# A change to a kernel

A Trainium2 kernel in raw Bass. Each change is traced through the code before it is run; then its result is given, and at the end why.

## The inputs

From the reference program:

~~~python
D_MODEL = 1024
BATCH = 1
SEQ = 512
DEPTH = 2
DEC_BATCH = 1
DEC_SEQ = 32
PAST_LEN = 256
CHUNK = 64
N_META = 16
A_HEADS = 8
A_NOPE = 64
A_ROPE = 32
A_V = 64
A_LORA = 256
ROPE_THETA = 10000.0
B_QHEADS = 8
B_KVHEADS = 2
B_G = B_QHEADS // B_KVHEADS
B_HD = 64
B_WINDOW = 128
B_WCHUNKS = B_WINDOW // CHUNK
C_HEADS = 4
C_DK = 128
C_DV = 256
C_LOWRANK = 16
C_TAU = 16.0
C_BLOCK = 16
D_FF = 4 * D_MODEL
N_BRANCH = 3
Q_BLOCK = 128
EPS = 1e-6
NEG = -1e30
SPLITS = (A_HEADS * A_NOPE, A_HEADS * A_ROPE, A_LORA, A_ROPE,
          B_QHEADS * B_HD, B_KVHEADS * B_HD, B_KVHEADS * B_HD,
          C_HEADS * C_DK, C_HEADS * C_DK, C_HEADS * C_DV, C_LOWRANK, C_HEADS * C_DV,
          N_BRANCH * D_MODEL)
D_IN = sum(SPLITS)
kernel_name = 'hybrid_mla_swa_gla_stream_step'
_drawn_inputs = setup_inputs
def setup_inputs(seed: int = 0) -> dict:
    key = jax.random.key(seed)
    ks = iter(jax.random.split(key, 32))
    def nrm(shape, scale=1.0):
        return scale * jax.random.normal(next(ks), shape, jnp.float32)
    def gain(shape):
        return 1.0 + 0.05 * jax.random.normal(next(ks), shape, jnp.float32)
    win = min(B_WINDOW, PAST_LEN)
    return {
        'x_prompt': nrm((BATCH, SEQ, D_MODEL)),
        'x_sample': nrm((DEC_BATCH, DEC_SEQ, D_MODEL)),
        'cache_A_ckv': nrm((DEPTH, DEC_BATCH, PAST_LEN, A_LORA)),
        'cache_A_krope': nrm((DEPTH, DEC_BATCH, PAST_LEN, A_ROPE)),
        'cache_A_meta_ckv': nrm((DEPTH, DEC_BATCH, N_META, A_LORA)),
        'cache_A_meta_krope': nrm((DEPTH, DEC_BATCH, N_META, A_ROPE)),
        'cache_B_k': nrm((DEPTH, DEC_BATCH, win, B_KVHEADS, B_HD)),
        'cache_B_v': nrm((DEPTH, DEC_BATCH, win, B_KVHEADS, B_HD)),
        'cache_B_meta_k': nrm((DEPTH, DEC_BATCH, N_META, B_KVHEADS, B_HD)),
        'cache_B_meta_v': nrm((DEPTH, DEC_BATCH, N_META, B_KVHEADS, B_HD)),
        'state_C': nrm((DEPTH, DEC_BATCH, C_HEADS, C_DK, C_DV), 0.5),
        'meta_tokens': nrm((N_META, D_MODEL)),
        'g_pre_mix': gain((DEPTH, D_MODEL)),
        'w_in': nrm((DEPTH, D_MODEL, D_IN), D_MODEL ** -0.5),
        'g_kv': gain((DEPTH, A_LORA)),
        'w_uk': nrm((DEPTH, A_LORA, A_HEADS, A_NOPE), A_LORA ** -0.5),
        'w_uv': nrm((DEPTH, A_LORA, A_HEADS, A_V), A_LORA ** -0.5),
        'b_sinks': nrm((DEPTH, B_QHEADS), 0.5),
        'w_alpha': nrm((DEPTH, C_LOWRANK, C_HEADS * C_DK), C_LOWRANK ** -0.5),
        'b_alpha': nrm((DEPTH, C_HEADS * C_DK), 0.1),
        'g_gla': gain((DEPTH, C_DV)),
        'w_up_a': nrm((DEPTH, A_HEADS * A_V, D_MODEL), (A_HEADS * A_V) ** -0.5),
        'w_up_b': nrm((DEPTH, B_QHEADS * B_HD, D_MODEL), (B_QHEADS * B_HD) ** -0.5),
        'w_up_c': nrm((DEPTH, C_HEADS * C_DV, D_MODEL), (C_HEADS * C_DV) ** -0.5),
        'w_out': nrm((DEPTH, D_MODEL, D_MODEL), D_MODEL ** -0.5),
        'g_post_mix': gain((DEPTH, D_MODEL)),
        'g_pre_mlp': gain((DEPTH, D_MODEL)),
        'w_ff1': nrm((DEPTH, D_MODEL, D_FF), D_MODEL ** -0.5),
        'w_ff2': nrm((DEPTH, D_FF, D_MODEL), D_FF ** -0.5),
        'g_post_mlp': gain((DEPTH, D_MODEL)),
    }
def setup_inputs(seed=0):
    import zlib
    import numpy as np
    out = dict(_drawn_inputs(seed))
    spreads = {}
    factors = {'b_sinks': 8.0}
    for name, (base, spread) in spreads.items():
        noise = np.random.default_rng([zlib.crc32(name.encode()), seed]).standard_normal(out[name].shape)
        drawn = base * np.exp(spread * noise) if base else spread * noise
        out[name] = jnp.asarray(drawn.astype(out[name].dtype))
    for name, factor in factors.items():
        out[name] = (out[name] * factor).astype(out[name].dtype)
    return out
~~~

## The kernel

This version passes the check below. Parts that the changes do not touch are left out, as marked.

~~~python
import concourse.bass as bass
from concourse import mybir
from contextlib import ExitStack
import numpy as np
F32 = mybir.dt.float32
F32R = mybir.dt.float32r
ALU = mybir.AluOpType
ACT = mybir.ActivationFunctionType
AX = mybir.AxisListType
P = 128
D = 1024
KD = D // P
SEQ, META, DEC = 512, 16, 32
T = SEQ + META + DEC
HALF = T // 2
DEPTH = 2
CHUNK = 64
PAST = 256
LORA, KL = 256, 2
A_HEADS, A_NOPE, A_ROPE, A_V = 8, 64, 32, 64
B_HEADS, B_KV, B_HD = 8, 2, 64
B_G = B_HEADS // B_KV
WIN = 128
# ... lines 24 to 29 left out
META0, SAMP0 = SEQ, SEQ + META
MIXED = META + DEC
CKEYS = PAST + META
NBLK = T // BLK
K_META, K_FRAME = CKEYS + META + DEC, CKEYS + 2 * META + DEC
KCOLS = K_FRAME + SEQ
# ... lines 36 to 81 left out
        self.count = {e: 0 for e in ("pe", "act", "dve", "pool")}
        self.known = known
        self.seen = {}
    def done(self, engine, name=None):
        self.count[engine] += 1
        if name is not None:
            assert (engine, name) not in self.seen, name
            self.seen[engine, name] = self.count[engine]
        return 1
# ... lines 91 to 94 left out
def build(nc, io, known):
    st = Steps(known)
    ctx = ExitStack()
    with ctx:
# ... lines 99 to 110 left out
        row = 4 * T
# ... lines 112 to 143 left out
        def c_(name, rows=P):
            a, w = CONST[name]
            return const[0:rows, a:a + w]
# ... lines 147 to 151 left out
        def wt(name, shape, dt=F32, off=None):
# ... lines 153 to 157 left out
        kra, _ = wt("kra", [P, T])
        keep = wk["next"]
        state, _ = wt("state", [P, 8, C_DV])
        amat, _ = wt("amat", [P, T])
        ktok, _ = wt("ktok", [P, 6, 128])
        ebl = [wt(f"ebl{i}", [P, T])[0] for i in range(2)]
        cproj = [wt(f"cproj{i}", [P, 6, T])[0] for i in range(2)]
        kend, _ = wt("kend", [P, T])
        bcum = [wt(f"bcum{i}", [P, T])[0] for i in range(2)]
        zlog, _ = wt("zlog", [P, T])
        ztmp, _ = wt("ztmp", [P, T])
        lsig, _ = wt("lsig", [P, T])
        level, _ = wt("level", [P, 2 * SEQ + (SEQ + DEC) + 3 * T + HALF])
# ... lines 171 to 181 left out
        q_cat = at("q_cat", [P, A_HEADS, T], F32, keep)
        oa_raw = at("oa_raw", [P, 4, 2, T], F32, keep)[:, :, 0, :]
        oa_lo = at("oa_lo", [P, 4, 2, T], F32R, keep)[:, :, 0, :]
        oa_hi = at("oa_hi", [P, 4, 2, T], F32R, keep)[:, :, 1, :]
        wk["next"] = keep + 8 * row
        k_cat, k_off = wt("k_cat", [P, A_HEADS, KCOLS])
        qr = at("qr", [P, 2, T], F32, k_off + 6 * 4 * KCOLS)
        qcos = at("qcos", [P, T], F32, k_off + 4 * 4 * KCOLS)
        ckv, _ = wt("ckv", [P, KL, T])
        cct = at("cct", [P, KL, CKEYS], F32, r_x + 4 * row)
        va, _ = wt("va", [P, 4, 512])
        va_48, _ = wt("va_48", [P, 512])
        va_mix, va_cm = va_48[0:MIXED, :], va_48[64:64 + META, :]
        va_c, _ = wt("va_c", [P, 2, 512])
        p_off = wk["next"]
        prob = [wt(f"prob{i}", [P, 1056])[0] for i in range(2)]
# ... lines 198 to 200 left out
        ptf, _ = wt("ptf", [P, 2, 512])
        ptm, _ = wt("ptm", [META, 256])
        stat, _ = wt("stat", [P, 2, 24])
# ... lines 204 to 211 left out
        kb, _ = wt("kb", [P, T])
        vb, _ = wt("vb", [P, T])
        v_own, _ = wt("v_own", [P, 4, 128])
        v_prev, _ = wt("v_prev", [80, 3, 128])
        v_mix, _ = wt("v_mix", [MIXED, 128])
        kb_c, _ = wt("kb_c", [P, WIN + META])
        vb_c, _ = wt("vb_c", [P, 128])
        vb_cm, _ = wt("vb_cm", [META, 128])
        assert wk["next"] <= p_off, (wk["next"], p_off)
        dps = [ctx.enter_context(nc.psum_tensor(f"dense{i}", [P, 512], F32)) for i in range(2)]
        ps = ctx.enter_context(nc.psum_tensor("att", [P, 6, 512], F32))
        S0, S1, M_, T0, T1, O_ = range(6)
        PAIRS = [slice(0, 2), slice(3, 5)]
        pe_done, act_done, dve_done, pool_done = (sem(n) for n in ("pe_done", "act_done", "dve_done", "pool_done"))
# ... lines 226 to 276 left out
        TAIL, TAIL_SELF = {}, 2 * 128 + 4 * (META + DEC) // 2 + DEC // 2
# ... lines 278 to 343 left out
        def layer(l, block):
            H = (slice(0, HALF), slice(HALF, T))
            def A(e, n):
                return st.at(e, n)
# ... lines 348 to 383 left out
            def dense(k=1):
                for _ in range(k):
                    order.append(("dense", next(dn)))
# ... lines 387 to 423 left out
            order.append(("prep_a", "square"))
            dense()
            gla_steps((last, "v out"))
            order.append(("prep_a", 0))
            for steps in ((1, 2), (3, 4, 5), (10, 11), (6, 7), (8, 9, 12, 13)):
                dense()
# ... lines 430 to 440 stand in the diff
            order.append(("prep_b", 1))
            dense(2)
            jobs_b = [("b", kv, i) for kv in range(2) for i in range(5)]
            for j in range(len(jobs_b) + 2):
                order.append(("att", "b", j))
                dense()
# ... lines 447 to 459 left out
            JOBS = {"a": jobs, "b": jobs_b}
# ... lines 461 to 478 left out
            def sig_free(b, n):
                if b == "c":
                    return (dve_done, A("dve", f"evac {UIDX['up_c', n - 2]} 0 1")) if n >= 2 else (dve_done, A("dve", f"gla out {C_HEADS - 1} 1"))
# ... lines 482 to 496 stand in the diff
                sp.dma_start(par[:, :], io["par"][bass.ds(l, 1), :, :].rearrange("a p n -> (a p) n")).then_inc(par_loaded, 16)
                sp.wait_ge(rest_loaded, 16)
                sp.dma_start(w_alpha[96:112, :], io["w_alpha"][bass.ds(l, 1), :, :].rearrange("a p n -> (a p) n")).then_inc(par_loaded, 16)
                def load(slot, u):
                    sp.dma_start(wraw[slot][:, :], io["w"][bass.ds(l * NU + u, 1), :, :].rearrange("a p n -> (a p) n")
                                 ).then_inc(w_loaded[slot], 16)
                for u in range(WSLOTS, NU):
                    sp.wait_ge(pe_done, A("pe", f"dense {u - WSLOTS}"))
# ... lines 505 to 508 left out
                for n, slot in enumerate(AHEAD):
                    sp.wait_ge(pe_done, A("pe", f"dense {NU - WSLOTS + n}"))
# ... lines 511 to 516 left out
            def _(pe):
                first_use = set()
                def dense_unit(u):
                    kind, n = UNITS[u]
                    nout, kt = outs_of(kind)
# ... lines 522 to 579 left out
                def gla(h, s):
# ... lines 581 to 592 left out
                    if s == "p lev 0":
# ... lines 594 to 596 left out
                        for i, pair in enumerate(PAIR):
                            pe.wait_ge(dve_done, A("dve", f"gla lev {h} {i}"))
                            for n_, m in enumerate(pair):
                                e = level_of(m)
                                rows = 64 if m == 64 else P
                                for sb in range(4):
                                    c0 = 256 * n_ + 64 * sb
                                    late = halves_of(m, e[:, 128 * sb:128 * sb + 128])[1]
                                    mm = pe.matmul(ps[0:rows, PAIR_BANK[i], c0:c0 + 64].rearrange("p (g t) -> p g t", t=m),
                                                   e[:, 128 * sb:128 * sb + rows], late, start=(n_ == 0 and sb == 0), stop=True,
                                                   skip_group_check=True)
                            mm.then_inc(pe_done, st.done("pe", f"gla lev {h} {i}"))
                    if s == "p lev 1":
# ... lines 610 to 629 left out
                        for a, n in ((META0, META), (SAMP0, DEC)):
                            c0 = TAIL_SELF + a - META0
                            mm = pe.matmul(ps[0:n, O_, c0:c0 + n], kk[:, a:a + n], q[:, a:a + n], start=False, stop=True,
                                           skip_group_check=True)
# ... lines 634 to 666 left out
                    if s == "p o":
                        pe.wait_ge(dve_done, A("dve", f"gla state {h}"))
                        for vt in range(2):
                            for sb in range(6):
                                a, n = SUPER[sb]
                                if n == 128:
                                    dst = ps[:, (M_, O_)[vt], a:a + n]
                                else:
                                    dst = ps[:, T1, 48 * vt + a - SEQ:48 * vt + a - SEQ + n]
# ... lines 676 to 738 left out
                def scores(br, j):
                    _, t, i = JOBS[br][j]
                    if br == "a":
                        if j >= 1:
                            pe.wait_ge(dve_done, A("dve", f"a shift {j - 1}"))
                        if j == 0:
                            pe.wait_ge(k_spread, 16 * A_HEADS)
                            for e, name in PREP_A_OVER:
                                pe.wait_ge({"act": act_done, "dve": dve_done, "pool": pool_done}[e], A(e, name))
                        for a in range(2):
# ... lines 749 to 762 stand in the diff
                        else:
                            pe.wait_ge(act_done, A("act", "b vtok"))
                            pe.wait_ge(dve_done, A("dve", "b vtok"))
                            pe.wait_ge(dve_done, A("dve", f"evac {UIDX['qb', 3]} 0 1"))
                            pe.wait_ge(b_loaded, 48)
                        r64 = slice(64 * t, 64 * t + 64)
                        for g in range(B_G):
                            if i < 4:
                                c0 = 208 * (g % 2)
                                qc = slice(128 * i, 128 * i + 128)
                                parts = [(0, 192, kb[r64, 128 * i - 64:128 * i + 128])] if i > 0 else [(64, 128, kb[r64, qc])]
                                parts.append((192, META, kb[r64, META0:SAMP0]))
                                rows = P
                            else:
                                c0 = 192 * (g % 2)
                                qc = slice(META0, T)
                                parts = [(0, WIN + META, kb_c[r64, :]), (WIN + META, MIXED, kb[r64, META0:T])]
                                rows = MIXED
                            for n_, (o, w, key) in enumerate(parts):
                                mm = pe.matmul(ps[0:rows, S0 + g // 2, c0 + o:c0 + o + w], qb[r64, g, qc], key,
                                               start=(g % 2 == 0 and n_ == 0), stop=True, skip_group_check=True)
                    mm.then_inc(pe_done, st.done("pe", f"{br} scores {j}"))
                def turn(br, j):
                    _, t, i = JOBS[br][j]
                    pe.wait_ge(pool_done, A("pool", f"{br} prob {j}"))
                    if j >= 1:
# ... lines 789 to 807 stand in the diff
                                o = 0 if i > 0 else -64
                                c = slice(128 * g, 128 * g + 128)
                                if i > 0:
                                    pe.transpose(ps[0:64, T1, c], pb[:, g, 0:64], c_("ident"))
                                pe.transpose(ps[:, T0, c], pb[:, g, 64 + o:192 + o], c_("ident"))
                                mm = pe.matmul(ps[64:80, T1, c], pb[:, g, 192 + o:208 + o], c_("ident"), start=True, stop=True,
                                               skip_group_check=True)
                            else:
                                idn = const[0:MIXED, 0:MIXED]
                                c = slice(48 * g, 48 * g + 48)
                                pe.transpose(ps[:, T0, c], pb[0:MIXED, g, 0:WIN], idn)
                                pe.transpose(ps[0:MIXED, T1, c], pb[0:MIXED, g, 144:192], idn)
                                mm = pe.transpose(ps[0:META, M_, c], pb[0:MIXED, g, 128:144], idn)
                    mm.then_inc(pe_done, st.done("pe", f"{br} turn {j}"))
                def values(br, j):
                    _, t, i = JOBS[br][j]
                    pe.wait_ge(dve_done, A("dve", f"{br} turned {j}"))
# ... lines 825 to 843 stand in the diff
                            dst = ps[64 * t:64 * t + 64, O_, 0:512]
                            pe.matmul(dst, v_own[:, i, hc], ptf[:, 0, :], start=True, stop=False)
                            r = slice(0 if i > 0 else 64, 80)
                            mm = pe.matmul(dst, v_prev[r, max(i - 1, 0), hc], ptf[r, 1, :], start=False, stop=True)
                        else:
                            dst = ps[64 * t:64 * t + 64, O_, 0:192]
# ... lines 850 to 853 left out
                def prep_b(s):
                    if s == 0:
                        pe.wait_ge(act_done, A("act", f"evac {UIDX['vb', 0]} 0 1"))
                        pe.wait_ge(dve_done, A("dve", f"a o {len(jobs) - 1}"))
# ... lines 858 to 861 left out
                        for i in range(3):
                            pe.matmul(ps[64:80, T1, 128 * i:128 * i + 128], vb[:, META0:SAMP0], c_("ident"), start=True, stop=True,
                                      skip_group_check=True)
# ... lines 865 to 889 left out
            def _(act):
# ... lines 891 to 894 left out
                count = {"stored": 0}
# ... lines 896 to 902 left out
                def round_tile(dst, src, wait, name):
                    act.wait_ge(*wait)
                    act.activation(dst, src, ACT.Copy).then_inc(act_done, st.done("act", name))
                def link(ins, name=None):
                    ins.then_inc(act_done, st.done("act", name))
                    act.wait_ge(act_done, st.count["act"])
# ... lines 909 to 970 left out
                def square(u, hf, src):
# ... lines 972 to 974 left out
                    dst = sqsum if n == 0 else sqpart[n % 2]
# ... lines 976 to 1092 left out
                def prep_a(s):
# ... lines 1094 to 1130 left out
                    if s not in ("square", "load", 0) and prep_evac(s) == "act":
# ... lines 1132 to 1149 left out
                        else:
                            for i, (_, _, n, dst) in enumerate(VA_TILES[s - 10]):
                                act.activation(dst, ps[0:n, pair.start + i, :], ACT.Copy).then_inc(
                                    act_done, st.done("act", f"prep a {s}" if i == len(VA_TILES[s - 10]) - 1 else None))
                def att(br, j):
# ... lines 1155 to 1174 stand in the diff
                for step in order:
                    if step[0] == "dense":
                        evac(step[1])
                        after_evac(step[1])
# ... lines 1179 to 1190 left out
                    elif step[0] == "prep_b":
                        if step[1] == 0:
                            act.wait_ge(pe_done, A("pe", f"a values {len(jobs) - 1}"))
                            for dst, name in ((kb_c, "b_k"), (vb_c, "b_v"), (vb_cm, "b_vm")):
                                act.dma_start(dst[:, :], io[name][bass.ds(l, 1)].rearrange("a p n -> (a p) n")).then_inc(b_loaded, 16)
# ... lines 1196 to 1220 left out
            def _(dve):
                def link(ins, name=None):
                    ins.then_inc(dve_done, st.done("dve", name))
                    dve.wait_ge(dve_done, st.count["dve"])
# ... lines 1225 to 1232 left out
                def evac(u, outs=None):
# ... lines 1234 to 1243 left out
                    for o in (range(outs_of(kind)[0]) if outs is None else outs):
                        for hf in range(2):
# ... lines 1246 to 1248 left out
                            if kind.startswith("gate"):
                                dve.wait_ge(act_done, A("act", f"gate ln {u} {hf}"))
                                s = sig[:, n % 2, c]
                                ins = dve.scalar_tensor_tensor(s, src, 0.0, s, ALU.min, ALU.subtract)
# ... lines 1253 to 1278 left out
                            elif kind == "up_c":
# ... lines 1280 to 1282 left out
                                ins = dve.tensor_tensor(y[:, n, c], sig[:, n % 2, c], src, ALU.mult)
                            elif kind in ("up_a", "up_b"):
                                dve.wait_ge(act_done, A("act", f"sig {UIDX['gate_' + kind[-1], n + o]} {hf}"))
                                ins = dve.tensor_tensor(sig[:, o, c], sig[:, o, c], src, ALU.mult)
                            elif kind == "ff2":
# ... lines 1288 to 1292 left out
                                else:
                                    if hf == 0:
                                        dve.wait_ge(dve_done, A("dve", f"evac {UIDX['ff2', n - 8]} 0 1"))
                                    ins = dve.tensor_tensor(facc[:, m, c], facc[:, m, c], src, ALU.add)
# ... lines 1297 to 1338 left out
                def gla(h, s):
# ... lines 1340 to 1349 left out
                    if s.startswith("v lev"):
# ... lines 1351 to 1355 left out
                        for m in PAIR[i]:
                            for (e0, e1), (t0, t1) in spans_of(m):
# ... lines 1358 to 1361 left out
                                ins = dve.tensor_tensor(e_late, e_late, q_late, ALU.mult)
# ... lines 1363 to 1377 left out
                    if s.startswith("v amat"):
# ... lines 1379 to 1404 left out
                        else:
# ... lines 1406 to 1410 left out
                            for a, n in ((META0, META), (SAMP0, DEC)):
                                c0 = TAIL_SELF + a - META0
# ... lines 1413 to 1455 left out
                def prep_a(s):
# ... lines 1457 to 1482 left out
                    if s >= 4 and prep_evac(s) == "dve":
                        pair = prep_pair(s)
                        dve.wait_ge(pe_done, A("pe", f"prep a {s}"))
                        if s < 8:
                            if s == 7:
                                dve.wait_ge(act_done, A("act", "qraw 1"))
                            for a, r in ((0, slice(0, 64)), (1, slice(64, 128))):
# ... lines 1490 to 1492 left out
                                dve.tensor_copy(k_cat[0:64, h, CKEYS:K_META], ps[r, pair.start + 1, 256:256 + MIXED]).then_inc(dve_done, st.done("dve"))
                                dve.tensor_copy(k_cat[0:64, h, K_META:K_FRAME], ps[r, pair.start + 1, 256:256 + META]
                                                ).then_inc(dve_done, st.done("dve", f"prep a {s}" if a == 1 else None))
                        elif s < 10:
                            for a, r in ((0, slice(0, 64)), (1, slice(64, 128))):
                                h = 4 * (s - 8) + a
                                dve.tensor_copy(k_cat[0:64, h:h + 3:2, 0:CKEYS], ps[r, pair, 0:CKEYS]
                                                ).then_inc(dve_done, st.done("dve", f"prep a {s}" if a == 1 else None))
                        else:
                            for i, (_, _, n, dst) in enumerate(VA_TILES[s - 10]):
                                dve.tensor_copy(dst, ps[0:n, pair.start + i, :]).then_inc(dve_done, st.done("dve", f"prep a {s}" if i == len(VA_TILES[s - 10]) - 1 else None))
                def att(br, j, up):
# ... lines 1505 to 1511 stand in the diff
                        sm = stat[0:rows, j % 2, :]
                        dve.wait_ge(pe_done, A("pe", f"{br} scores {j}"))
                        if j >= 2:
                            dve.wait_ge(pe_done, A("pe", f"{br} turn {j - 2}"))
                            dve.wait_ge(pool_done, A("pool", f"{br} prob {j - 2}"))
                        elif br == "b":
                            dve.wait_ge(pe_done, A("pe", f"a turn {len(jobs) - 1}"))
                        if br == "a" and i < 4:
                            nf = 128 * (i + 1)
                            c0 = nf if i == 3 else META + nf
                            link(dve.memset(ps[0:CHUNK, S0:S1 + 1, c0 - CHUNK:c0], NEG))
                        if br == "a" and i < 3:
# ... lines 1524 to 1530 stand in the diff
                            dve.tensor_reduce(sm[:, 0:2], ps[:, S0:S1 + 1, 0:nf], AX.X, ALU.max).then_inc(dve_done, st.done("dve"))
                            link(dve.tensor_reduce(sm[:, 2:4], mt, AX.X, ALU.max))
                            link(dve.tensor_tensor(sm[:, 4:6], sm[:, 0:2], sm[:, 2:4], ALU.max))
# ... lines 1534 to 1548 stand in the diff
                                    dist = c_("dist")[:, 208 - nk:208]
                                else:
                                    src = ps[0:rows, S0 + g // 2, 192 * (g % 2):192 * (g % 2) + 192]
                                    dist = c_("dist_s", rows)
                                slope = 2.0 ** -(4 * t + g + 1)
                                dve.scalar_tensor_tensor(pb[0:rows, g, 0:nk], dist, -slope / B_SCALE, src, ALU.mult, ALU.add
                                                         ).then_inc(dve_done, st.done("dve", f"b bias {j}" if g == 3 else None))
                            link(dve.tensor_scalar(pb[0:rows, :, nk], p_("sinks", 4 * t, 4, rows), 1.0 / B_SCALE, None, ALU.mult))
# ... lines 1557 to 1563 stand in the diff
                        jj = j - 1
                        _, t, i = JOBS[br][jj]
                        if jj >= 1:
# ... lines 1567 to 1580 stand in the diff
                            dve.tensor_copy(ptf[r, 1, :], ps[r, T1, :]).then_inc(dve_done, st.done("dve", f"b turned {jj}"))
                        else:
                            dve.tensor_copy(ptf[:, 0, 0:192], ps[:, T0, 0:192]).then_inc(dve_done, st.done("dve"))
                            dve.tensor_copy(ptf[0:MIXED, 1, 0:192], ps[0:MIXED, T1, 0:192]).then_inc(dve_done, st.done("dve"))
                            dve.tensor_copy(ptm[:, 0:192], ps[0:META, M_, 0:192]).then_inc(dve_done, st.done("dve", f"b turned {jj}"))
                    if j >= 2:
                        jj = j - 2
                        _, t, i = JOBS[br][jj]
                        dve.wait_ge(pe_done, A("pe", f"{br} values {jj}"))
# ... lines 1590 to 1595 stand in the diff
                            dve.tensor_copy(ob_raw[r, :, qc], ps[r, O_, 0:4 * w].rearrange("p (g n) -> p g n", g=4)
# ... lines 1597 to 1605 stand in the diff
                        evac(step[1], [1] if early else None)
                    elif step[0] == "norm":
                        norm(step[1])
                    elif step[0] == "tokens":
# ... lines 1610 to 1614 left out
                    elif step[0] == "prep_b":
                        if step[1] == 1:
                            dve.wait_ge(pe_done, A("pe", "b vtok"))
                            dve.tensor_copy(v_prev[:, :, :].rearrange("p a n -> p (a n)"), ps[0:80, T1, 0:384]).then_inc(dve_done, st.done("dve"))
                            dve.tensor_copy(v_mix[:, :], ps[0:MIXED, M_, 0:128]).then_inc(dve_done, st.done("dve", "b vtok"))
# ... lines 1620 to 1623 left out
                    elif step[0] == "split_y":
                        for k in Y_SPLIT[step[1]]:
                            if lo_engine("y", k) == "dve":
                                dve.wait_ge(act_done, A("act", f"y hi {k}"))
# ... lines 1628 to 1630 left out
            def _(pool):
                def link(ins, name=None):
                    ins.then_inc(pool_done, st.done("pool", name))
                    pool.wait_ge(pool_done, st.count["pool"])
# ... lines 1635 to 1667 left out
                def gla(h, s):
# ... lines 1669 to 1673 left out
                    if s.startswith("v arg"):
# ... lines 1675 to 1678 left out
                        for m in PAIR[i]:
                            for (e0, e1), (t0, t1) in spans_of(m):
# ... lines 1681 to 1683 left out
                                pool.tensor_tensor(e_first, ref, b_first, ALU.subtract).then_inc(pool_done, st.done("pool"))
                                ins = pool.tensor_tensor(e_late, b_late, ref, ALU.subtract)
                                done = m == PAIR[i][1] and t1 in (SEQ if m == 32 else T,)
                                ins.then_inc(pool_done, st.done("pool", f"gla arg {h} {i}" if done else None))
                    if s == "v end":
                        if h > 0:
                            pool.wait_ge(pe_done, A("pe", f"gla ktok {h - 1} 1"))
                        for a, w, b in ((0, 128, 4), (META0, META, 1), (SAMP0, DEC, 1)):
                            src = bc[:, a:a + w * b].rearrange("p (b t) -> p b t", b=b)
                            pool.tensor_tensor(kend[:, a:a + w * b].rearrange("p (b t) -> p b t", b=b),
                                               src[:, :, w - 1:w].to_broadcast([P, b, w]), src, ALU.subtract
                                               ).then_inc(pool_done, st.done("pool", f"gla kend {h}" if a == SAMP0 else None))
                def att(br, j):
# ... lines 1697 to 1711 stand in the diff
                        lo_tile(ob_lo[:, :, BLOCKS[i]], ob_raw[:, :, BLOCKS[i]], ob_hi[:, :, BLOCKS[i]], f"ob lo {i}", f"ob hi {i}")
                for step in order:
                    if step[0] == "dense":
                        evac(step[1])
# ... lines 1716 to 1746 left out
def shape_constants():
    c = np.zeros((P, NCONST), np.float32)
    def put(name, value, rows=P):
# ... lines 1750 to 1778 left out
    seen = (k // CHUNK <= q // CHUNK) & (k // CHUNK > q // CHUNK - WIN // CHUNK)
# ... lines 1780 to 1812 left out
        elif kind in ("up_a", "up_b"):
# ... lines 1814 to 1843 left out
    two = range(DEPTH)
# ... lines 1845 to 1870 left out
    _, known = program(None)
    nc, _ = program(known)
# ... lines 1873 to 1883 left out
~~~

## The check

Each version is built for the chip and then run in the instruction-level simulator with its race detector on. The run must end, and the outputs must be finite and agree with the reference within bounds. A version can fail by a data race, a semaphore race, a deadlock, NaN or inf, wrong values, a read of memory that it has not written, or a refusal by the build. The simulator fills memory that was never written with NaN and refuses most reads of bytes that still belong to an earlier tile. The race detector takes semaphore waits and drains, with what follows from them, as order. Queue order serves between TensorE's matmuls and transposes, except in the row-tile case below; on another engine it does not order a compute instruction's write after an earlier compute instruction's read, whatever the distance. It also counts as data races, when nothing orders them, two engines on one PSUM bank and 32-partition quadrant, reads included; two matmuls from different row tiles of one tiling mode into one bank and quadrant; and two Pool instructions in which different Q7 cores both read or both write the same 16 partitions, the cores being counted from each operand's start partition. A wait on an engine's compute instruction covers its earlier compute instructions. Most reads of SBUF or PSUM bytes last written under another tensor's name are refused, padding included.

## Change 1, to the kernel above

~~~diff
--- before.py
+++ after.py
@@ -430,11 +430,10 @@
                 if steps[0] == 1:
                     gla_steps((last, "v oc"))
                 order += [("prep_a", s) for s in steps]
-            jobs = [("a", t, i) for t in range(4) for i in range(5)]
+            jobs = [("a", t, i) for t in range(4) for i in range(4)]
             for j in range(len(jobs) + 2):
                 order.append(("att", "a", j))
-                if j not in (5, 10, 15, 21):
-                    dense()
+                dense()
             dense(2)
             order.append(("prep_b", 0))
             dense(2)
@@ -482,15 +481,17 @@
                 if b == "a" and n < 2:
                     return dve_done, A("dve", f"evac {UIDX['up_c', n + 6]} 0 1")
                 return pool_done, A("pool", f"y a {n + 6}" if n < 2 else f"y {b} {n - 2}")
+            def tiles_of(br, i):
+                return (0, 4) if br == "a" and i == 0 else (i,)
             def key_count(br, i):
                 if br == "a":
                     return 128 * (i + 1) + META if i < 4 else 320
                 return (144 if i == 0 else 208) if i < 4 else 192
-            def prob_view(br, j):
-                _, t, i = JOBS[br][j]
+            def prob_view(br, j, i):
                 nk = key_count(br, i)
                 if br == "a":
-                    return prob[j % 2][:, 0:2 * nk].rearrange("p (a n) -> p a n", a=2)
+                    c0 = 2 * key_count("a", 0) if i == 4 else 0
+                    return prob[j % 2][:, c0:c0 + 2 * nk].rearrange("p (a n) -> p a n", a=2)
                 return prob[j % 2][:, 0:4 * (nk + 1)].rearrange("p (a n) -> p a n", a=4)
             @block.sync
             def _(sp):
@@ -749,14 +750,14 @@
                             h = 2 * t + a
                             if i < 3:
                                 mm = pe.matmul(ps[:, S0 + a, 0:META + 128 * (i + 1)], q_cat[:, h, 128 * i:128 * i + 128],
-                                               k_cat[:, h, K_META:K_FRAME + 128 * (i + 1)], start=True, stop=True)
-                            elif i == 3:
+                                               k_cat[:, h, K_META:K_FRAME + 128 * (i + 1)], start=True, stop=True, skip_group_check=True)
+                            else:
                                 pe.matmul(ps[:, S0 + a, 0:SEQ], q_cat[:, h, 384:SEQ], k_cat[:, h, K_FRAME:KCOLS], start=True, stop=True)
                                 mm = pe.matmul(ps[:, M_, META * a:META * a + META], q_cat[:, h, 384:SEQ], k_cat[:, h, K_META:K_FRAME],
                                                start=(a == 0), stop=True, skip_group_check=True)
-                            else:
-                                mm = pe.matmul(ps[0:MIXED, S0 + a, 0:K_META], q_cat[:, h, META0:T], k_cat[:, h, 0:K_META],
-                                               start=True, stop=True)
+                            if i == 0:
+                                mm = pe.matmul(ps[0:MIXED, S0 + a, 144:144 + K_META], q_cat[:, h, META0:T], k_cat[:, h, 0:K_META],
+                                               start=False, stop=True, skip_group_check=True)
                     else:
                         if j >= 1:
                             pe.wait_ge(dve_done, A("dve", f"b bias {j - 1}"))
@@ -789,19 +790,19 @@
                         pe.wait_ge(dve_done, A("dve", f"{br} turned {j - 1}"))
                     if j >= 2:
                         pe.wait_ge(dve_done, A("dve", f"{br} o {j - 2}"))
-                    pb = prob_view(br, j)
+                    pb = prob_view(br, j, i)
                     if br == "a":
                         for a in range(2):
-                            if i < 4:
-                                for kt in range(i + 1):
-                                    pe.transpose(ps[:, T0 + a, 128 * kt:128 * kt + 128], pb[:, a, META + 128 * kt:META + 128 * kt + 128],
-                                                 c_("ident"))
-                                mm = pe.transpose(ps[0:META, O_, 256 + 128 * a:384 + 128 * a],
-                                                  pb[:, a, 0:META], c_("ident"))
-                            else:
+                            for kt in range(i + 1):
+                                pe.transpose(ps[:, T0 + a, 128 * kt:128 * kt + 128], pb[:, a, META + 128 * kt:META + 128 * kt + 128],
+                                             c_("ident"))
+                            mm = pe.transpose(ps[0:META, O_, 256 + 128 * a:384 + 128 * a],
+                                              pb[:, a, 0:META], c_("ident"))
+                            if i == 0:
+                                pm = prob_view(br, j, 4)
                                 idn = const[0:MIXED, 0:MIXED]
                                 for n_, (c0, w) in enumerate(((0, 128), (128, 128), (CKEYS, MIXED), (PAST, META))):
-                                    mm = pe.transpose(ps[0:w, T0 + a, 48 * n_:48 * n_ + 48], pb[0:MIXED, a, c0:c0 + w], idn)
+                                    mm = pe.transpose(ps[0:w, T0 + a, 128 + 48 * n_:176 + 48 * n_], pm[0:MIXED, a, c0:c0 + w], idn)
                     else:
                         for g in range(B_G):
                             if i < 4:
@@ -825,19 +826,20 @@
                     if j >= 1:
                         pe.wait_ge(dve_done, A("dve", f"{br} o {j - 1}"))
                     if br == "a":
-                        w = 128 if i < 4 else MIXED
-                        if i < 4:
-                            parts = [(va[:, kt, :], lambda a, kt=kt: ptf[:, a, 128 * kt:128 * kt + 128]) for kt in range(i + 1)]
-                            parts.append((va_mix[0:META, :], lambda a: ptm[:, 128 * a:128 * a + 128]))
-                        else:
-                            parts = [(va_c[:, 0, :], lambda a: ptf[:, a, 0:48]), (va_c[:, 1, :], lambda a: ptf[:, a, 48:96]),
-                                     (va_mix[:, :], lambda a: ptf[0:MIXED, a, 96:144]),
-                                     (va_cm[:, :], lambda a: ptf[64:64 + META, a, 144:192])]
-                        for n_, (v, pt) in enumerate(parts):
-                            for a in range(2):
-                                hc = slice(64 * (2 * t + a), 64 * (2 * t + a) + 64)
-                                mm = pe.matmul(ps[64 * a:64 * a + 64, O_, 0:w], v[:, hc], pt(a),
-                                               start=(n_ == 0), stop=(n_ == len(parts) - 1))
+                        for tile in tiles_of(br, i):
+                            c = slice(0, 128) if tile < 4 else slice(128, 128 + MIXED)
+                            if tile < 4:
+                                parts = [(va[:, kt, :], lambda a, kt=kt: ptf[:, a, 128 * kt:128 * kt + 128]) for kt in range(i + 1)]
+                                parts.append((va_mix[0:META, :], lambda a: ptm[:, 128 * a:128 * a + 128]))
+                            else:
+                                parts = [(va_c[:, 0, :], lambda a: ptf[:, a, 128:176]), (va_c[:, 1, :], lambda a: ptf[:, a, 176:224]),
+                                         (va_mix[:, :], lambda a: ptf[0:MIXED, a, 224:272]),
+                                         (va_cm[:, :], lambda a: ptf[64:64 + META, a, 272:320])]
+                            for n_, (v, pt) in enumerate(parts):
+                                for a in range(2):
+                                    hc = slice(64 * (2 * t + a), 64 * (2 * t + a) + 64)
+                                    mm = pe.matmul(ps[64 * a:64 * a + 64, O_, c], v[:, hc], pt(a),
+                                                   start=(n_ == 0), stop=(n_ == len(parts) - 1), skip_group_check=True)
                     else:
                         hc = slice(64 * t, 64 * t + 64)
                         if i < 4:
@@ -1155,20 +1157,21 @@
                     n = len(JOBS[br])
                     if j < n:
                         _, t, i = JOBS[br][j]
-                        pb = prob_view(br, j)
-                        nk = key_count(br, i)
-                        rows = P if i < 4 else MIXED
-                        act.wait_ge(dve_done, A("dve", f"{br} shift {j}"))
                         k = 2 if br == "a" else 4
-                        w = nk if br == "a" else nk + 1
                         sc = A_SCALE if br == "a" else B_SCALE
-                        for a in range(k):
-                            act.activation(pb[0:rows, a, 0:w], pb[0:rows, a, 0:w], ACT.Exp, scale=sc,
-                                           accum_out=stat[0:rows, j % 2, 8 + a:9 + a]
-                                           ).then_inc(act_done, st.done("act", f"{br} exp {j}" if a == k - 1 else None))
-                    if br == "a" and j >= 6 and (j - 6) % 5 == 0:
-                        t = (j - 6) // 5
-                        round_tile(oa_hi[:, t, :], oa_raw[:, t, :], (dve_done, A("dve", f"a o {5 * t + 4}")), f"oa hi {t}")
+                        for tile in tiles_of(br, i):
+                            act.wait_ge(dve_done, A("dve", f"{br} shift {j} {tile}"))
+                            pb = prob_view(br, j, tile)
+                            w = pb.shape[2]
+                            rows = P if tile < 4 else MIXED
+                            s0 = 10 if br == "a" and tile == 4 else 8
+                            for a in range(k):
+                                act.activation(pb[0:rows, a, 0:w], pb[0:rows, a, 0:w], ACT.Exp, scale=sc,
+                                               accum_out=stat[0:rows, j % 2, s0 + a:s0 + a + 1]
+                                               ).then_inc(act_done, st.done("act", f"{br} exp {j} {tile}" if a == k - 1 else None))
+                    if br == "a" and j >= 5 and (j - 5) % 4 == 0:
+                        t = (j - 5) // 4
+                        round_tile(oa_hi[:, t, :], oa_raw[:, t, :], (dve_done, A("dve", f"a o {4 * t + 3}")), f"oa hi {t}")
                     if br == "b" and j >= 7:
                         i = j - 7
                         round_tile(ob_hi[:, :, BLOCKS[i]], ob_raw[:, :, BLOCKS[i]], (dve_done, A("dve", f"b o {j - 2}")), f"ob hi {i}")
@@ -1505,7 +1508,7 @@
                     n = len(JOBS[br])
                     if j < n:
                         _, t, i = JOBS[br][j]
-                        pb = prob_view(br, j)
+                        pb = prob_view(br, j, i)
                         nk = key_count(br, i)
                         k = 2 if br == "a" else 4
                         rows = P if i < 4 else MIXED
@@ -1524,7 +1527,9 @@
                             link(dve.tensor_reduce(sm[:, 4:6], ps[:, S0:S1 + 1, 0:nk], AX.X, ALU.max))
                             mx = sm[:, 4:6].rearrange("p (a n) -> p a n", n=1)
                             dve.tensor_tensor(pb[:, :, :], ps[:, S0:S1 + 1, 0:nk], mx.to_broadcast([P, 2, nk]), ALU.subtract
-                                              ).then_inc(dve_done, st.done("dve", f"a shift {j}"))
+                                              ).then_inc(dve_done, st.done("dve", f"a shift {j} {i}"))
+                            if i > 0:
+                                st.seen["dve", f"a shift {j}"] = st.count["dve"]
                         elif br == "a" and i == 3:
                             nf = nk - META
                             mt = ps[0:rows, M_, 0:32].rearrange("p (a n) -> p a n", a=2)
@@ -1534,15 +1539,19 @@
                             mx = sm[:, 4:6].rearrange("p (a n) -> p a n", n=1)
                             dve.tensor_tensor(pb[:, :, META:nk], ps[:, S0:S1 + 1, 0:nf], mx.to_broadcast([P, 2, nf]), ALU.subtract).then_inc(dve_done, st.done("dve"))
                             dve.tensor_tensor(pb[:, :, 0:META], mt, mx.to_broadcast([P, 2, META]), ALU.subtract
-                                              ).then_inc(dve_done, st.done("dve", f"a shift {j}"))
-                        elif br == "a":
+                                              ).then_inc(dve_done, st.done("dve", f"a shift {j} {i}"))
+                            st.seen["dve", f"a shift {j}"] = st.count["dve"]
+                        if br == "a" and i == 0:
+                            pb = prob_view(br, j, 4)
+                            rows = MIXED
+                            sm = stat[0:rows, j % 2, :]
                             ms = c_("mask_s", MIXED).rearrange("p (a n) -> p a n", a=1).to_broadcast([MIXED, 2, 320])
-                            link(dve.tensor_tensor(pb[0:rows, :, :], ps[0:rows, S0:S1 + 1, 0:320], ms, ALU.add))
-                            link(dve.tensor_reduce(sm[:, 4:6], pb[0:rows, :, :], AX.X, ALU.max))
-                            mx = sm[:, 4:6].rearrange("p (a n) -> p a n", n=1)
+                            link(dve.tensor_tensor(pb[0:rows, :, :], ps[0:rows, S0:S1 + 1, 144:464], ms, ALU.add), f"a shift {j}")
+                            link(dve.tensor_reduce(sm[:, 6:8], pb[0:rows, :, :], AX.X, ALU.max))
+                            mx = sm[:, 6:8].rearrange("p (a n) -> p a n", n=1)
                             dve.tensor_tensor(pb[0:rows, :, :], pb[0:rows, :, :], mx.to_broadcast([rows, 2, 320]), ALU.subtract
-                                              ).then_inc(dve_done, st.done("dve", f"a shift {j}"))
-                        else:
+                                              ).then_inc(dve_done, st.done("dve", f"a shift {j} 4"))
+                        elif br == "b":
                             for g in range(4):
                                 if i < 4:
                                     src = ps[:, S0 + g // 2, 208 * (g % 2) + 208 - nk:208 * (g % 2) + 208]
@@ -1557,7 +1566,7 @@
                             link(dve.tensor_reduce(sm[:, 4:8], pb[0:rows, :, :], AX.X, ALU.max))
                             mx = sm[:, 4:8].rearrange("p (a n) -> p a n", n=1)
                             dve.tensor_tensor(pb[0:rows, :, :], pb[0:rows, :, :], mx.to_broadcast([rows, 4, nk + 1]), ALU.subtract
-                                              ).then_inc(dve_done, st.done("dve", f"b shift {j}"))
+                                              ).then_inc(dve_done, st.done("dve", f"b shift {j} {i}"))
                     if up is not None:
                         evac(up, [0])
                     if 1 <= j <= n:
@@ -1567,14 +1576,12 @@
                             dve.wait_ge(pe_done, A("pe", f"{br} values {jj - 1}"))
                         dve.wait_ge(pe_done, A("pe", f"{br} turn {jj}"))
                         if br == "a":
-                            if i < 4:
-                                nf = 128 * (i + 1)
-                                dve.tensor_copy(ptf[:, :, 0:nf], ps[:, T0:T1 + 1, 0:nf]).then_inc(dve_done, st.done("dve"))
-                                dve.tensor_copy(ptm[:, 0:256], ps[0:META, O_, 256:512]).then_inc(dve_done, st.done("dve", f"a turned {jj}"))
-                            else:
-                                dve.tensor_copy(ptf[:, :, 0:96], ps[:, T0:T1 + 1, 0:96]).then_inc(dve_done, st.done("dve"))
-                                dve.tensor_copy(ptf[0:MIXED, :, 96:144], ps[0:MIXED, T0:T1 + 1, 96:144]).then_inc(dve_done, st.done("dve"))
-                                dve.tensor_copy(ptf[64:64 + META, :, 144:192], ps[0:META, T0:T1 + 1, 144:192]).then_inc(dve_done, st.done("dve", f"a turned {jj}"))
+                            nf = 224 if i == 0 else 128 * (i + 1)
+                            dve.tensor_copy(ptf[:, :, 0:nf], ps[:, T0:T1 + 1, 0:nf]).then_inc(dve_done, st.done("dve"))
+                            if i == 0:
+                                dve.tensor_copy(ptf[0:MIXED, :, 224:272], ps[0:MIXED, T0:T1 + 1, 224:272]).then_inc(dve_done, st.done("dve"))
+                                dve.tensor_copy(ptf[64:64 + META, :, 272:320], ps[0:META, T0:T1 + 1, 272:320]).then_inc(dve_done, st.done("dve"))
+                            dve.tensor_copy(ptm[:, 0:256], ps[0:META, O_, 256:512]).then_inc(dve_done, st.done("dve", f"a turned {jj}"))
                         elif i < 4:
                             dve.tensor_copy(ptf[:, 0, :], ps[:, T0, :]).then_inc(dve_done, st.done("dve"))
                             r = slice(0 if i > 0 else 64, 80)
@@ -1590,6 +1597,8 @@
                         qc = slice(128 * i, 128 * i + 128) if i < 4 else slice(META0, T)
                         w = 128 if i < 4 else MIXED
                         if br == "a":
+                            if i == 0:
+                                dve.tensor_copy(oa_raw[:, t, META0:T], ps[:, O_, 128:128 + MIXED]).then_inc(dve_done, st.done("dve"))
                             dve.tensor_copy(oa_raw[:, t, qc], ps[:, O_, 0:w]).then_inc(dve_done, st.done("dve", f"a o {jj}"))
                         else:
                             r = slice(64 * t, 64 * t + 64)
@@ -1597,9 +1606,13 @@
                                             ).then_inc(dve_done, st.done("dve", f"b o {jj}"))
                     if j < n:
                         k = 2 if br == "a" else 4
-                        sm = stat[0:P if JOBS[br][j][2] < 4 else MIXED, j % 2, :]
-                        dve.wait_ge(act_done, A("act", f"{br} exp {j}"))
-                        dve.reciprocal(sm[:, 12:12 + k], sm[:, 8:8 + k]).then_inc(dve_done, st.done("dve", f"{br} rsum {j}"))
+                        i = JOBS[br][j][2]
+                        for tile in tiles_of(br, i):
+                            s0 = 2 if br == "a" and tile == 4 else 0
+                            sm = stat[0:P if tile < 4 else MIXED, j % 2, :]
+                            dve.wait_ge(act_done, A("act", f"{br} exp {j} {tile}"))
+                            dve.reciprocal(sm[:, 12 + s0:12 + s0 + k], sm[:, 8 + s0:8 + s0 + k]
+                                           ).then_inc(dve_done, st.done("dve", f"{br} rsum {j} {tile}"))
                 for at_step, step in enumerate(order):
                     if step[0] == "dense":
                         early = order[at_step - 1][0] == "att" and UNITS[step[1]][0] in ("up_a", "up_b")
@@ -1697,15 +1710,18 @@
                     n = len(JOBS[br])
                     if j < n:
                         _, t, i = JOBS[br][j]
-                        pb = prob_view(br, j)
                         k = 2 if br == "a" else 4
-                        rows = P if i < 4 else MIXED
-                        w = pb.shape[2]
-                        pool.wait_ge(dve_done, A("dve", f"{br} rsum {j}"))
-                        rs = stat[0:rows, j % 2, 12:12 + k].rearrange("p (a n) -> p a n", n=1).to_broadcast([rows, k, w])
-                        pool.tensor_tensor(pb[0:rows, :, :], pb[0:rows, :, :], rs, ALU.mult).then_inc(pool_done, st.done("pool", f"{br} prob {j}"))
-                    if br == "a" and j >= 6 and (j - 6) % 5 == 0:
-                        t = (j - 6) // 5
+                        for tile in tiles_of(br, i):
+                            pool.wait_ge(dve_done, A("dve", f"{br} rsum {j} {tile}"))
+                            pb = prob_view(br, j, tile)
+                            w = pb.shape[2]
+                            rows = P if tile < 4 else MIXED
+                            s0 = 14 if br == "a" and tile == 4 else 12
+                            rs = stat[0:rows, j % 2, s0:s0 + k].rearrange("p (a n) -> p a n", n=1).to_broadcast([rows, k, w])
+                            pool.tensor_tensor(pb[0:rows, :, :], pb[0:rows, :, :], rs, ALU.mult
+                                               ).then_inc(pool_done, st.done("pool", f"{br} prob {j}" if tile == tiles_of(br, i)[-1] else None))
+                    if br == "a" and j >= 5 and (j - 5) % 4 == 0:
+                        t = (j - 5) // 4
                         lo_tile(oa_lo[:, t, :], oa_raw[:, t, :], oa_hi[:, t, :], f"oa lo {t}", f"oa hi {t}")
                     if br == "b" and j >= 7:
                         i = j - 7
~~~

### Trace

1. Hunks in order.
- `jobs`: branch a drops from 20 jobs to 16; `dense()` follows every att step.
- `tiles_of`, `prob_view(br, j, i)`: job i=0 carries tiles 0 and 4; tile 4 sits at column 288 of `prob[j % 2]`.
- `scores`: mixed scores go to banks S0/S1, columns 144:464, `start=False`.
- `turn`: mixed transposes go to T0/T1, columns 128:320.
- `values`: mixed output goes to O_, columns 128:176.
- ACT `att`: Exp per tile, `stat` 8:10 or 10:12; `oa hi` every 4 steps.
- DVE `att`: new names `shift {j} {tile}`; mixed max in `stat` 6:8; `ptf` copies to column 320; extra `oa_raw` copy; reciprocal per tile.
- Pool `att`: one multiply per tile, `stat` 12:14 or 14:16; `oa lo` every 4 steps.

2. Does the `dense()` count hold? Before: `range(22)` less 4 skipped is 18. After: `range(18)` is 18. `next(dn)` is consumed equally.

3. Do dense units move ahead of their inputs? Let d0 to d17 be the units in the loop. Before, `oa hi t` came at j = 6, 11, 16, 21, after 5, 9, 13, 17 units (j=0..4 give 5, j=5 none), with d17 at j=20, so 18 for the last. After, j = 5, 9, 13, 17 follow 5, 9, 13, 17 units, and d17 follows j=17. The `oa hi` steps come no later relative to the units. The last `a o 15` is emitted at j=17 (jj=15), and ACT waits for `a o {4*3+3}` = 15 in the same step. The unit list itself is left out.

4. Shapes of `prob`. Tile 0: nk=144, columns 0:288. Tile 4: c0=288, 288+640=928, within 1056. Tile 3: 2·528=1056. The views for tiles 0 and 4 are disjoint.

5. Scores, j=0. `ps[:, S0 + a, 0:144]` has `start=True`, then `ps[0:48, S0 + a, 144:464]` has `start=False`; K_META = 272+16+32 = 320, and 464 ≤ 512. Does the second matmul add onto stale data? The Trainium skill, "PSUM — Partial Sum Buffer", states that a first matmul clears the written bits of the whole bank on the quadrants it writes, and that a later matmul overwrites where the bit is clear. The first covers 128 partitions and sets only columns 0:144, so the second overwrites. Both contract over 128 rows, so no row tile differs.

6. Release of S0/S1. PE waits on `a shift {j - 1}`. For i=0 that name sits on `link(dve.tensor_tensor(pb[0:rows, :, :], ps[0:rows, S0:S1 + 1, 144:464], ms, ALU.add), f"a shift {j}")`, the last PSUM read of the job, and covers the earlier DVE reads. For i=1,2,3 `st.seen` takes the count just after the subtract. The memset for i=0 writes columns 80:144 and misses the mixed scores.

7. `stat` columns, slot j%2. Tile 0 uses 4:6, 8:10, 12:14; tile 4 uses 6:8, 10:12, 14:16; i=3 uses 0:6, 8:10, 12:14. Old readers: column 6:8 of slot 0 at j=4 was last read by the subtract of j=0; `link` waits since then cover it. Column 4:6 is no longer rewritten inside the job. Columns 10:12 at j=4: the last reader is `rsum 0 4`, and ACT waits on `shift 4 4`, a later DVE instruction. Columns 14:16: Pool `prob 0` read them, and DVE waits `prob {j - 2}` at j=2, the name now lying on the last tile. In branch b the reduce into 4:8 follows a `link`. All closed.

8. Exp against DVE. ACT on tile 0 (columns 0:288) runs while DVE works on 288:928; the bytes are disjoint. The new DVE write to `pb` tile 4 follows `turn {j - 2}` and `prob {j - 2}`. For j<2 the tile 0 write precedes it under the same conditions; the earlier users of these bytes are in lines left out.

9. Pool, job i=0. Two instructions are issued in turn: `pool.tensor_tensor(pb[0:128], pb[0:128], rs)` for tile 0, then after `wait_ge(dve_done, rsum j 4)` the same on rows 0:48. Nothing on `pool_done` orders them: `rsum j 4` follows `exp j 4`, not Pool. Is this a race under the Q7 rule? It requires different cores on the same 16 partitions, counted from each operand's start partition. Every operand of both starts at partition 0, so core k takes partitions 16k to 16k+15 in both. The bytes are disjoint as well (`prob` 0:288 against 288:928, `stat` 12:14 against 14:16). `lo_tile` at j=5, 9, 13, 17 uses full-partition views starting at 0 and now neighbours jobs with i=1; its body is left out.

10. Turn, i=0. T0+a columns 0:128 take the frame tile; mixed pieces land at 128:176, 176:224, 224:272, 272:320 with w = 128, 128, 48, 16, sources 0, 128, 272, 256 wide within 320. Transposes overwrite; clearing bits leaves data. Is there a row-tile conflict in T0? The 128-row transpose and the 48-row transposes both start at partition 0, row tile 0. The O_ transpose writes 256:512. PE waits `turned {j - 1}` and `o {j - 2}` before writing, so DVE is off those banks.

11. DVE copies. `ptf[:, :, 0:224]` reads columns written on all 128 partitions (w=128). Columns 224:272 are read on 48 rows, 272:320 on 16 rows into partitions 64:80, matching `ptf[64:64 + META, a, 272:320]` in `values`. `turned` is on the last copy. They follow `values {jj - 1}` and `turn {jj}`. PE's next instruction on O_ or T waits on `turned`. Nothing unwritten is read.

12. Values, i=0. Tile 0 group: `start` on n_=0 for a=0 (quadrants 0,1) and a=1 (quadrants 2,3), then the meta part accumulates. Tile 4 starts afterwards; its clear hits a finished group, whose data stay. Columns 128:176 avoid 256:512.

13. Row tiles in O_. New sequence into one quadrant: `va_mix[0:16]` (K=16, partition 0, tile 0), `va_c` twice (K=128), `va_mix` (K=48, partition 0), `va_cm` (K=16, partition 64). The K=16 matmuls at partitions 0 and 64 are different row tiles of the same tiling mode, 32 rows by 64 columns, in bank O_, same quadrants for equal a. Is there a wait between them? Before, they lay in different jobs: `values j` waited on `o {j - 1}`, which follows `values {j - 1}`. Now both sit in one `values` call with no `wait_ge` between tiles. The K=48 and K=16 pair in the old code differed in mode (48 rounds to 64 rows, 16 to 32). The check says queue order serves TensorE except across row tiles. The same skill page quotes that different row tiles cannot access one bank at the same time and that software must synchronise them. Six matmuls of other modes lie between for the a=0 pair in issue terms: the meta matmul a=1, four `va_c`, two `va_mix`, so seven. The printed rule gives no credit for distance or for a mode change between them, though an intervening full-array matmul shares rows with both and could carry order transitively: K=16 at rows 0:32 precedes K=128, which precedes K=16 at rows 64:96, each link between non-conflicting-mode instructions. Since queue order serves on each such link, the chain orders the pair if the detector follows it. In the old code a like pair across `turn`: the K=48 transposes never met a different row tile, so there is no precedent.

14. Weighing. Counts, names, waits, bits and ranges close. The riskiest new access is the pair in step 13, K=16 at partition 0 and K=16 at partition 64 into O_ in one `values` call with no semaphore. The stated rule counts two matmuls from different row tiles of one mode into one bank and quadrant as a race, and excepts them from queue order. It arises at `values 0` on every schedule. The K=128 matmuls between them may close it. The forecast is a data race, with a pass as the alternative.

Verdict before the run: it fails with a data race (chance of passing: 42 in 100).

### Result

The version failed with a data race.

~~~text
PsumBankConflict: PSUM bank conflict (core 0): PE WRITE(att) and the earlier PE WRITE(att) both use PSUM bank 7, partitions 0-31, and nothing orders them: the earlier instruction is PE instruction #2147 and engine PE is only synchronized with PE instructions through #2088. PSUM collision: two Tensor Engine matmuls from different row tiles (stationary operands at SBUF partitions 0 and 64, tiling mode 32x64) write the same PSUM bank quadrant (partitions 0-63 and 0-63) without ordering. The PE array runs different row tiles of one tiling mode concurrently; on trn2 this is NRT error 1004 (PSUM_COLLISION) at 4 or more fp32 columns per matmul and silently wrong sums at 1-2 columns.
Prior Instruction I-3903 :  PE Matmult out=[dt.float32@att_set+2560:[[3072, 64], [1, 128]]] in=[dt.float32@ptm_117_set:[[256, 16], [1, 128]], dt.float32@va_48_110_set:[[512, 16], [1, 64]]] start_tensor_calc=False stop_tensor_calc=True tile_size=(32, 64) tile_position=(0, 0) 
Current Instruction I-3911 :  PE Matmult out=[dt.float32@att_set+2688:[[3072, 64], [1, 48]]] in=[dt.float32@ptf_116_set+65808:[[1024, 16], [1, 48]], dt.float32@va_48_110_set+32768:[[512, 16], [1, 64]]] start_tensor_calc=False stop_tensor_calc=True tile_size=(32, 64) tile_position=(64, 0) 
~~~

## Trying a fix

Step 13 found it: in `values 0` the `ptm` matmul, tile position (0, 0), and the `va_48` one at (64, 0), both 32x64, write bank 7 unordered. A PE wait must separate them; before tile 4's group, one wait covers both values of `a`.

~~~diff
--- before.py
+++ after.py
@@ -833,4 +833,6 @@
                                 parts.append((va_mix[0:META, :], lambda a: ptm[:, 128 * a:128 * a + 128]))
                             else:
+                                mm.then_inc(pe_done, st.done("pe"))
+                                pe.wait_ge(pe_done, st.count["pe"])
                                 parts = [(va_c[:, 0, :], lambda a: ptf[:, a, 128:176]), (va_c[:, 1, :], lambda a: ptf[:, a, 176:224]),
                                          (va_mix[:, :], lambda a: ptf[0:MIXED, a, 224:272]),
~~~

At the `else`, `mm` is tile 0's last matmul, a=1 of the `ptm` part. Waiting for its increment also covers a=0, so both `va_cm` matmuls are ordered behind both. Each of the four i=0 jobs adds one unnamed `pe_done` count, and named counts are recomputed from `st`. The wait needs only work already issued, so no deadlock is expected. A second fault later in the run, past `values 0`, remains the main risk. Chance of passing: 84 in 100.

The patched version passed the check.

The run shows no other fault that the check finds; the patched version was not run on a chip. The patch cures the fault. The cause's "A PE wait must separate them" is too strong: separate banks would also do. Only the `va_cm` matmuls need the order, so the wait also gives up any overlap of tile 0's last matmuls with those on `va_c` and `va_mix`. The merged jobs stay.

## Why change 1 failed

The deciding rule comes from the message, and the Trainium skill, "PSUM — Partial Sum Buffer", agrees: different row tiles of one tiling mode may not write one bank and quadrant unsynchronised, and disjoint columns do not separate them.

Before the change these matmuls lay in different jobs, ordered by the wait on `{br} o {j - 1}`, which follows `values {j - 1}`.

On a chip an overlap gives error 1004 by both sources. Whether the pair overlaps with seven matmuls of mixed modes issued between them is not settled (not run).

The trace in hindsight. Step 13 decided it, naming the pair that the message reports. Its count of seven matmuls between holds (3911 − 3903 − 1 = 7). Six matmuls of other modes do lie between, the four on `va_c` and the two on `va_mix`. Its list is wrong to put the meta matmul for a=1 among them: that one runs in the pair's own mode and makes the seventh. The counts of step 3 stand: in the new loop j = 5, 9, 13, 17 follow 5, 9, 13, 17 units, and in the old one j = 6, 11, 16, 21 followed 5, 9, 13, 18, the 17 given first for the last being corrected to 18 in the same step. The result settles the doubt of steps 13 and 14: intervening K=128 matmuls give no order in the race detector. Step 9's remark that `lo_tile` "now neighbours jobs with i=1" is wrong in two ways: the old j = 6, 11, 16 were jobs with i=1 as well, and j=17 has no job. Step 7's "no longer rewritten" of column 4:6 is wrong about the old code: no job of branch a wrote those columns twice there. Steps 3, 8 and 9 rested on left-out lines; the patched version, which leaves those parts as they were, passed.

To carry over. When two matmul groups that a semaphore used to separate are merged into one TensorE step on one PSUM bank, list each matmul's row and column counts and start partition. Two of one tiling mode from different row tiles that write one quadrant need a wait, an explicit drain or separate banks, whatever columns they write.
